# A change to a kernel

A Trainium2 kernel in Tile. Each change is traced through the code before it is run; then its result is given, and at the end why.

## The inputs

From the reference program:

~~~python
D_MODEL = 1024
BATCH = 1
SEQ = 512
DEPTH = 2
N_MIXERS = 2
RMS_EPS = 1e-6
GM_CHUNK = 128
GM_WIDTH = 2 * D_MODEL
GM_GROUPS = 8
GM_GROUP_DIM = GM_WIDTH // GM_GROUPS
RET_QK_DIM = 256
RET_HEADS = D_MODEL // RET_QK_DIM
RET_V_DIM = 2 * D_MODEL // RET_HEADS
RET_CHUNK = 128
ROPE_BASE = 10000.0
D_FF = 4 * D_MODEL
N_A = (DEPTH + 1) // 2
N_B = DEPTH // 2
kernel_name = "hybrid_gmlp_retention_trunk"
_drawn_inputs = setup_inputs
def setup_inputs(seed: int = 0) -> dict:
    key = jax.random.key(seed)
    ks = jax.random.split(key, 16)
    f32 = jnp.float32
    nrm = lambda k, shape, scale: jax.random.normal(k, shape, f32) * scale
    return {
        "x": nrm(ks[0], (BATCH, SEQ, D_MODEL), 1.0),
        "norm_mix_g": 1.0 + nrm(ks[1], (DEPTH, D_MODEL), 0.02),
        "norm_ffn_g": 1.0 + nrm(ks[2], (DEPTH, D_MODEL), 0.02),
        "a_w_in": nrm(ks[3], (N_A, D_MODEL, 2 * GM_WIDTH), D_MODEL ** -0.5),
        "a_b_in": nrm(ks[4], (N_A, 2 * GM_WIDTH), 0.02),
        "a_v_norm_g": 1.0 + nrm(ks[5], (N_A, GM_WIDTH), 0.02),
        "a_w_s": nrm(ks[6], (N_A, GM_GROUPS, GM_CHUNK, GM_CHUNK), GM_CHUNK ** -0.5),
        "a_b_s": 1.0 + nrm(ks[7], (N_A, GM_GROUPS, GM_CHUNK), 0.02),
        "a_w_out": nrm(ks[8], (N_A, GM_WIDTH, D_MODEL), GM_WIDTH ** -0.5),
        "b_w_in": nrm(ks[9], (N_B, D_MODEL, 2 * RET_HEADS * (RET_QK_DIM + RET_V_DIM)), D_MODEL ** -0.5),
        "b_head_norm_g": 1.0 + nrm(ks[10], (N_B, RET_HEADS * RET_V_DIM), 0.02),
        "b_w_out": nrm(ks[11], (N_B, RET_HEADS * RET_V_DIM, D_MODEL), (RET_HEADS * RET_V_DIM) ** -0.5),
        "mlp_w1": nrm(ks[12], (DEPTH, D_MODEL, D_FF), D_MODEL ** -0.5),
        "mlp_w2": nrm(ks[13], (DEPTH, D_FF, D_MODEL), D_FF ** -0.5),
        "final_norm_g": 1.0 + nrm(ks[14], (D_MODEL,), 0.02),
    }
def setup_inputs(seed=0):
    import zlib
    import numpy as np
    out = dict(_drawn_inputs(seed))
    spreads = {}
    factors = {'a_b_in': 2.947,
     'a_v_norm_g': 16.573,
     'a_b_s': 18.127,
     'b_head_norm_g': 147.601,
     'final_norm_g': 23.462,
     'norm_ffn_g': 4.578}
    for name, (base, spread) in spreads.items():
        noise = np.random.default_rng([zlib.crc32(name.encode()), seed]).standard_normal(out[name].shape)
        drawn = base * np.exp(spread * noise) if base else spread * noise
        out[name] = __import__('jax').numpy.asarray(drawn.astype(out[name].dtype))
    for name, factor in factors.items():
        out[name] = (out[name] * factor).astype(out[name].dtype)
    return out
~~~

## The kernel

This version passes the check below. Parts that the changes do not touch are left out, as marked.

~~~python
from contextlib import ExitStack
import numpy as np
import concourse.bass as bass
import concourse.tile as tile
from concourse import mybir
from concourse.masks import make_identity
from concourse._compat import with_exitstack
F32 = mybir.dt.float32
F32R = mybir.dt.float32r
I32 = mybir.dt.int32
AF = mybir.ActivationFunctionType
ALU = mybir.AluOpType
PSUM = bass.MemoryType.PSUM
P = 128
T = 512
D = 1024
KD = D // P
NT = T // P
FF = 4096
GW = 2048
H = 4
DK = 256
DV = 512
EPS = 1e-6
GELU_C = 0.7978845608028654
GELU_K = 0.044715
# ... lines 27 to 37 stand in the diff
        raw = Raw(w[rows[0] : rows[1], c : c + 256].rearrange("(k p) n -> p k n", p=P))
        for i in range(2):
            out.append(Piece(raw, (slice(None), slice(None), slice(i * P, (i + 1) * P)), [P, 8, P]))
    return out
def pieces_t(w, rows, cols, parts=1):
    out = []
    for r in range(rows[0], rows[1], 512):
        raw = Raw(w[r : r + 512, cols[0] : cols[1]].rearrange("(k p) n -> p k n", p=P), parts)
        for i in range(2):
            out.append(Piece(raw, (slice(None), slice(2 * i, 2 * i + 2), slice(None)), [P, 2, 512]))
    return out
def pieces_o(w, rows, cols):
    out = []
    for c in range(cols[0], cols[1], 512):
        raw = Raw(w[rows[0] : rows[1], c : c + 512].rearrange("(k p) n -> p k n", p=P))
        for i in range(2):
            out.append(Piece(raw, (slice(None), slice(None), slice(i * 256, (i + 1) * 256)), [P, 4, 256]))
    return out
@with_exitstack
def trunk(ctx, tc, x, norm_mix_g, norm_ffn_g, a_w_in, a_b_in, a_v_norm_g, a_w_s, a_b_s, a_w_out,
          b_w_in, b_head_norm_g, b_w_out, mlp_w1, mlp_w2, final_norm_g, trig, decay, out):
    nc = tc.nc
# ... lines 60 to 66 stand in the diff
    ahead = {"raws": 2}
    def big(shape, dt, name):
        return bigp.tile(shape, dt, tag="big", name=name)
    def tmp(name, tag, bufs=2):
        return work.tile([P, T], F32, tag=tag, name=name, bufs=bufs)
    def zt(name):
        return tmp(name, "z", 4)
    def z2t(name):
        return tmp(name, "z2", 4)
    def acc(name):
        return psum.tile([P, 512], F32, tag="acc", name=name, bufs=6)
    def mis(name):
        return psum.tile([P, 512], F32, tag="mis", name=name, bufs=2)
    def f32(ap):
        return ap.bitcast(F32)
    ident = keep.tile([P, P], F32, name="ident")
    onesr = keep.tile([P, P], F32R, name="onesr")
    rows = keep.tile([P, P], F32, name="rows")
    rows2 = keep.tile([16, P], F32, name="rows2")
    gT = keep.tile([P, 80], F32, name="gT")
    wide = keep.tile([P, D], F32, name="wide")
    rbc, r2bc = wide[:, 0:T], wide[:, T:D]
    r4 = keep.tile([P, NT], F32, name="r4")
    rh4 = keep.tile([P, NT], F32, name="rh4")
    vgh = keep.tile([P, 16], F32, name="vgh")
    ssqv = keep.tile([P, NT, 4], F32, name="ssqv")
    rs4 = keep.tile([P, NT], F32, name="rs4")
    r2 = keep.tile([P, NT], F32, name="r2")
    ssf = keep.tile([P, NT, 2], F32, name="ssf")
    ms0 = keep.tile([P, NT], F32, name="ms0")
# ... lines 97 to 104 stand in the diff
        norm_mix_g.rearrange("l (k p) -> (l k) p", p=P),
        norm_ffn_g.rearrange("l (k p) -> (l k) p", p=P),
        a_v_norm_g.rearrange("l (k p) -> (l k) p", p=P),
        b_head_norm_g.rearrange("l (k p) -> (l k) p", p=P),
        a_b_in[0:1, 0:GW].rearrange("l (k p) -> (l k) p", p=P),
    ]
    nc.scalar.dma_start(out=rows2, in_=vecs[0])
    nc.scalar.copy(out=onesr, in_=rows)
    MIX, FFN, VG, HG, BU = 0, 16, 32, 48, 64
    order, steps, raws, pending = [], [], [], []
    pos = {"raw": 0, "piece": 0, "low": 0, "done": 0}
    def load_part(r):
        if r.tile is None:
            r.tile = big([P] + list(r.src.shape[1:]), F32, f"raw{raws.index(r)}")
        s = r.src.shape[1] // r.parts
# ... lines 120 to 132 stand in the diff
                nc.gpsimd.dma_start(out=r.tile, in_=src, accum_op=ALU.add)
            pos["raw"] += 1
    def prep_tiles(i):
        p = order[i]
        p.hi = wts.tile(p.shape, F32R, tag="wH", name=f"wH{i}", bufs=4)
        p.lo = wts.tile(p.shape, F32R, tag="wL", name=f"wL{i}", bufs=3)
    def prep(upto, low=None):
# ... lines 140 to 155 stand in the diff
    def advance():
        for g in list(pending):
            if next(g, "end") == "end":
                pending.remove(g)
    def flush():
        while pending:
            advance()
    def refill():
        n = pos["done"]
        prep(n + (LOOK if n >= 4 else 1), n + (LOOK - 1 if n >= 4 else 1))
# ... lines 166 to 173 stand in the diff
    def mm3(ps, ah, al, bh, bl, start, stop, resumed=False):
        for i, (a, b) in enumerate(((ah, bh), (ah, bl), (al, bh))):
            nc.tensor.matmul(ps, lhsT=a, rhs=b, start=start and i == 0, stop=stop and i == 2, skip_group_check=resumed)
    state = {}
# ... lines 178 to 184 stand in the diff
    def squares(k, gcol):
        if k == 0:
            state["ssq"] = tmp(f"ssq{gcol}", "ssq", 1)
            nc.scalar.activation(state["ssq"], xT[k], AF.Square)
        else:
            sq = tmp(f"sq{gcol}_{k}", "sq")
            nc.scalar.activation(sq, xT[k], AF.Square)
            nc.gpsimd.tensor_tensor(out=state["ssq"], in0=state["ssq"], in1=sq, op=ALU.add)
    def rsqrt(dst, a, n, name):
        y, t = [work.tile([P, n], F32, tag=f"rs{i}_{n}", name=f"{name}_{i}", bufs=2) for i in range(2)]
        nc.vector.tensor_scalar(out=t.bitcast(I32), in0=a.bitcast(I32), scalar1=1, scalar2=None, op0=ALU.logical_shift_right)
        nc.vector.tensor_scalar(out=y.bitcast(I32), in0=t.bitcast(I32), scalar1=-1.0, scalar2=float(0x5F3759DF - (1 << 31)), op0=ALU.mult, op1=ALU.add)
        for i in range(3):
            nc.vector.tensor_mul(t, y, y)
            nc.vector.scalar_tensor_tensor(out=t, in0=t, scalar=0.5, in1=a, op0=ALU.mult, op1=ALU.mult)
            nc.vector.scalar_tensor_tensor(out=dst if i == 2 else y, in0=t, scalar=1.5, in1=y, op0=ALU.subtract, op1=ALU.mult)
# ... lines 201 to 205 left out
    def split(src, name, low=nc.vector):
        tag = "uz" if src.shape[1] == T else "small"
        hi, lo = [work.tile(list(src.shape), F32R, tag=tag, name=f"{name}_{i}", bufs=2) for i in range(2)]
        nc.scalar.copy(out=hi, in_=src)
        low.tensor_tensor(out=lo, in0=src, in1=f32(hi), op=ALU.subtract)
        return hi, lo
    def stats(ssq, dst, scale, name):
        hi, lo = split(ssq, f"st_{name}", nc.gpsimd)
        yield
        ps = mis(f"st_{name}")
        nc.tensor.matmul(ps, lhsT=onesr, rhs=hi, start=True, stop=False)
        nc.tensor.matmul(ps, lhsT=onesr, rhs=lo, start=False, stop=True)
        own = tmp(f"own_{name}", "uz")
# ... lines 219 to 226 left out
        for part in split(src, f"sp_{name}"):
# ... lines 228 to 231 left out
        ps = mis(f"bc_{name}")
        nc.tensor.matmul(ps, lhsT=onesr, rhs=d[0], start=True, stop=False)
        nc.tensor.matmul(ps, lhsT=onesr, rhs=d[1], start=False, stop=True)
        nc.scalar.copy(out=dst, in_=ps)
# ... lines 236 to 244 left out
    def mm_o(p, t, ps, bH, bL):
        ts = slice(t * P, (t + 1) * P)
        for k in range(4):
            mm3(ps, p.hi[:, k, ts], p.lo[:, k, ts], bH[:, k, :], bL[:, k, :], k == 0, k == 3)
    def feat(p, bufs, evac, name, behind=None, bank=acc):
        def run(p):
            ps = bank(name)
            mm_f(p, ps, *bufs(), range(8), 7)
            advance()
            refill()
            if behind:
                behind()
            launch(evac(ps))
        step(run, p)
    def feat_late(p, q, evacs, name):
        def run(p, q):
            pa, pb = acc(f"{name}a"), acc(f"{name}b")
            flush()
            for r, ps in ((p, pa), (q, pb)):
                mm_f(r, ps, hH, hL, range(7), 7)
            for r, ps in ((p, pa), (q, pb)):
                mm_f(r, ps, hH, hL, [7], 7)
            advance()
            refill()
            launch(evacs[0](pa))
            launch(evacs[1](pb))
        step(run, p, q)
    def tokens(plist, bufs, evac, name, behind=None, last=None):
        accs = {}
        behind = behind or {}
        def one(i):
            def run(p):
                if i == 0:
                    for n in range(NT):
                        accs[n] = acc(f"{name}_{n}")
                aH, aL = bufs()
                for n in range(NT):
                    s = slice(n * P, (n + 1) * P)
                    for k in range(2):
                        kk = 2 * i + k
                        mm3(accs[n], aH[kk][:, s], aL[kk][:, s], p.hi[:, k, :], p.lo[:, k, :], kk == 0, kk == 7)
                advance()
                refill()
                if i in behind:
                    behind[i]()
                if i == 3:
                    for n in range(NT):
                        launch(evac(n, accs[n]))
            return run
        for i, p in enumerate(plist[:2] if last else plist):
            step(one(i), p)
        if last:
            step(lambda *ps: last(bufs, accs, evac, *ps), *plist[2:])
    def hs():
        return hH, hL
    win = a_w_in[0]
    v_raw, gu, yH, yL, bx = {}, {}, {}, {}, {}
    xr2 = [big([P, 2, NT, 256], F32, f"xr{b}") for b in range(2)]
    xb = x.rearrange("o (n p) d -> p (o n) d", p=P)
    def load_x(b, h=None):
        s = slice(0, 256) if h is None else slice(h * P, (h + 1) * P)
        nc.sync.dma_start(out=xr2[b // 2][:, b % 2, :, s], in_=xb[:, :, b * 256 + s.start : b * 256 + s.stop])
    def load_a():
        bx["v"] = big([P, GW], F32, "bvb")
        nc.sync.dma_start(out=bx["v"], in_=a_b_in[0, GW : 2 * GW].partition_broadcast(P))
        bx["ws"] = big([P, 2, 8, P], F32, "ws")
        nc.sync.dma_start(out=bx["ws"][:, 0], in_=a_w_s[0].rearrange("g t s -> t g s"))
    def columns(src, lo, hi):
        n = hi - lo
        ps = mis(f"g_t{lo}")
        nc.tensor.transpose(ps[:, 0:n], src[0:n, :], ident[0:n, 0:n])
        nc.vector.tensor_copy(gT[:, lo:hi], ps[:, 0:n])
    def x_chunk(k, first=None):
        ps = (mis, acc)[k // 2 % 2](f"xt{k}")
# ... lines 319 to 324 stand in the diff
            first[1]()
            nc.vector.scalar_tensor_tensor(out=hL[k], in0=ps, scalar=g, in1=f32(hH[k]), op0=ALU.mult, op1=ALU.subtract)
            nc.scalar.copy(out=xT[k], in_=ps)
        else:
            nc.scalar.copy(out=xT[k], in_=ps)
            norm_split(k, MIX)
    def ws_prep():
        w = bx["ws"]
        for i in range(2):
            ps = mis(f"wst{i}")
            for g in range(4):
                nc.tensor.transpose(ps[:, g * P : (g + 1) * P], w[:, 0, 4 * i + g, :], ident)
            nc.scalar.copy(out=w[:, 1, 4 * i : 4 * i + 4, :], in_=ps.rearrange("p (g t) -> p g t", t=P))
# ... lines 338 to 340 left out
        nc.gpsimd.tensor_scalar(out=bsh, in0=bsh, scalar1=0.5, scalar2=None, op0=ALU.mult)
        nc.gpsimd.tensor_scalar(out=vgh, in0=gT[:, VG : VG + 16], scalar1=0.5, scalar2=None, op0=ALU.mult)
    def gelu2(dst, z, z2):
        nc.vector.scalar_tensor_tensor(out=z2, in0=z2, scalar=1.0 / GELU_K, in1=z, op0=ALU.add, op1=ALU.mult)
        nc.scalar.activation(z2, z2, AF.Tanh, scale=GELU_C * GELU_K)
        yield
        nc.vector.scalar_tensor_tensor(out=dst, in0=z2, scalar=1.0, in1=z, op0=ALU.add, op1=ALU.mult)
    def evac_v(j):
        def ev(n, ps):
            if n == 0:
                v_raw[j] = big([P, NT, 512], F32, f"v{j}")
            z, z2 = zt(f"vz{j}_{n}"), z2t(f"vs{j}_{n}")
            nc.vector.scalar_tensor_tensor(out=z, in0=ps, scalar=r4[:, n : n + 1], in1=bx["v"][:, j * 512 : (j + 1) * 512], op0=ALU.mult, op1=ALU.add)
            nc.scalar.activation(z2, z, AF.Square)
            yield
            yield from gelu2(v_raw[j][:, n, :], z, z2)
            nc.scalar.activation(z2, v_raw[j][:, n, :], AF.Square, accum_out=ssqv[:, n, j : j + 1])
# ... lines 358 to 370 left out
    def evac_u(f):
        def ev(ps):
            j, c = f // 4, f % 4
            if c == 0:
                gu[j] = big([P, 4, T], F32, f"gu{j}")
            z, z2 = zt(f"uz{f}"), z2t(f"us{f}")
            nc.vector.tensor_mul(z, ps, rbc)
            nc.scalar.activation(z, z, AF.Identity, bias=gT[:, BU + f : BU + f + 1])
            nc.scalar.activation(z2, z, AF.Square)
            yield
            yield from gelu2(gu[j][:, c, :], z, z2)
        return ev
    def gate(f):
        j, c, g = f // 4, f % 4, f // 2
        ps = mis(f"sg{f}")
        for n in range(NT):
            nc.tensor.matmul(ps[:, n * P : (n + 1) * P], lhsT=v_raw[j][:, n, c * P : (c + 1) * P], rhs=bx["ws"][:, 1, g, :], start=True, stop=True)
        def gen():
            if c == 0:
                yH[j] = big([P, 4, T], F32R, f"yH{j}")
                yL[j] = big([P, 4, T], F32R, f"yL{j}")
            s = zt(f"sg{f}")
            nc.vector.scalar_tensor_tensor(
# ... lines 394 to 397 left out
                op0=ALU.mult,
                op1=ALU.add,
            )
            nc.gpsimd.tensor_tensor(out=s, in0=s, in1=gu[j][:, c, :], op=ALU.mult)
            yield
            nc.scalar.copy(out=yH[j][:, c, :], in_=s)
            yield
            nc.vector.tensor_sub(out=yL[j][:, c, :], in0=s, in1=f32(yH[j][:, c, :]))
        launch(gen())
    def evac_x(gcol=None, scaled=False):
        def ev(i, ps):
            if scaled:
                t = tmp(f"xs{i}", "uz")
                nc.vector.tensor_mul(t, ps, r2bc)
                nc.vector.tensor_add(xT[i], xT[i], t)
            else:
                nc.vector.tensor_add(xT[i], xT[i], ps)
# ... lines 415 to 428 stand in the diff
                    if behind:
                        behind()
                ev(2 * i + t, ps)
        step(run, p)
    def nxt(g, times=1):
        return lambda: [next(g, None) for _ in range(times)]
    nrm = norm("mix0")
    vl = [pieces_t(win, (0, D), (GW + 512 * j, GW + 512 * (j + 1)), parts=4 if j == 0 else 1) for j in range(4)]
    accs0 = {}
    def two_chunks(i):
        prep(i + 2)
        for k in (2 * i + 2, 2 * i + 3):
            x_chunk(k)
        for k in (2 * i, 2 * i + 1):
            squares(k, MIX)
    def v0(i):
        def run(p):
            if i == 0:
                for n in range(NT):
                    accs0[n] = acc(f"v0_{n}")
            if i in (1, 2):
                two_chunks(i)
            for k in range(2):
# ... lines 452 to 454 left out
                if i == 3:
                    prep(5 + k)
                    if k == 0:
                        squares(6, MIX)
                        squares(7, MIX)
                    next(nrm)
                wh, wl = p.hi[:, k, :], p.lo[:, k, :]
# ... lines 462 to 501 left out
    do(advance)
    for i in range(4):
        O(1, i, 8 + i)
        if i == 2:
            do(lambda: v_scale(3))
# ... lines 507 to 510 left out
    do(flush)
    for i in range(4):
        O(3, i)
    aH, aL = {}, {}
    def evac_a(q, i):
        def ev(ps):
            b = 2 * q + i // 4
            if i % 4 == 0:
                aH[b] = big([P, 4, T], F32R, f"aH{q}_{i}")
                aL[b] = big([P, 4, T], F32R, f"aL{q}_{i}")
            h, l = aH[b][:, i % 4, :], aL[b][:, i % 4, :]
            r, s = zt(f"r{i}"), z2t(f"rr{i}")
            nc.scalar.activation(r, ps, AF.Relu)
            nc.scalar.activation(s, r, AF.Square)
            nc.vector.tensor_mul(h, r, r)
            yield
            nc.vector.tensor_sub(out=l, in0=s, in1=f32(h))
        return ev
    def acts(q):
# ... lines 530 to 563 stand in the diff
    tab, qk, vv, pp, oo, gt = {}, {}, {}, {}, {}, {}
    POFF = [0, 512, 896, 1152]
    def load_b():
        tab["t"] = big([P, 4, T], F32, "trg")
        nc.sync.dma_start(out=tab["t"][:, 0:2, :], in_=trig)
        tab["d"] = big([P, H, T], F32, "dec")
        nc.sync.dma_start(out=tab["d"], in_=decay)
    def trig_scaled():
        for i in range(2):
            nc.vector.tensor_mul(tab["t"][:, 2 + i, :], tab["t"][:, i, :], rbc)
    def rope(h, which, pa, pb):
        cos, sin = tab["t"][:, 2, :], tab["t"][:, 3, :]
        if which == 0:
            qk[h] = (big([P, 4, T], F32R, f"qkH{h}"), big([P, 4, T], F32R, f"qkL{h}"))
        m = [zt(f"m{h}{which}{i}") for i in range(4)]
# ... lines 579 to 582 left out
        nc.gpsimd.tensor_tensor(out=m[0], in0=m[0], in1=m[1], op=ALU.subtract)
        nc.gpsimd.tensor_tensor(out=m[2], in0=m[2], in1=m[3], op=ALU.add)
        yield
        for i, mm in ((0, m[0]), (1, m[2])):
            hi, lo = qk[h][0][:, 2 * which + i, :], qk[h][1][:, 2 * which + i, :]
            nc.scalar.copy(out=hi, in_=mm)
            nc.vector.tensor_sub(out=lo, in0=mm, in1=f32(hi))
    def qk_unit(h, behind=None):
        behind = behind or {}
        for which in range(2):
            c0 = (QW, KW)[which] + h * DK
            pl = pieces_f(bw, (0, D), (c0, c0 + DK))
            got = []
            def evac(ps, which=which, got=got):
                got.append(ps)
                return rope(h, which, *got) if len(got) == 2 else iter(())
            for i in range(2):
                feat(pl[i], hs, evac, f"qk{h}{which}{i}", behind.get(2 * which + i))
    def evac_vv(h):
        def ev(n, ps):
            if n == 0:
                vv[h] = (big([P, NT, DV], F32R, f"vvH{h}"), big([P, NT, DV], F32R, f"vvL{h}"))
            hi, lo = vv[h][0][:, n, :], vv[h][1][:, n, :]
            nc.scalar.activation(hi, ps, AF.Copy, scale=r4[:, n : n + 1])
            nc.vector.scalar_tensor_tensor(out=lo, in0=ps, scalar=r4[:, n : n + 1], in1=f32(hi), op0=ALU.mult, op1=ALU.subtract)
            return iter(())
        return ev
    def scores(h, j):
# ... lines 611 to 614 left out
        ps = mis(f"sc{h}{j}")
# ... lines 616 to 618 left out
        def gen():
            pm = tmp(f"pm{h}{j}", "sq")
            hi, lo = pp[h][0][:, POFF[j] : POFF[j] + n], pp[h][1][:, POFF[j] : POFF[j] + n]
# ... lines 622 to 626 left out
    def av(h, c):
# ... lines 628 to 630 left out
        ph, pl = pp[h]
        ps = mis(f"av{h}{c}")
# ... lines 633 to 666 left out
    def evac_g(h, c):
        def ev(ps):
            if c == 0:
                gt[h] = big([P, 4, T], F32, f"gt{h}")
            z, s = zt(f"gz{h}{c}"), z2t(f"gs{h}{c}")
            nc.vector.tensor_mul(z, ps, rbc)
            nc.scalar.activation(s, z, AF.Sigmoid)
            yield
            nc.vector.tensor_mul(gt[h][:, c, :], z, s)
        return ev
    def v_unit(h, behind=None):
        tokens(pieces_t(bw, (0, D), (VW + h * DV, VW + (h + 1) * DV)), hs, evac_vv(h), f"vv{h}", behind)
    def g_unit(h, behind):
        pl = pieces_f(bw, (0, D), (GWT + h * DV, GWT + (h + 1) * DV))
        for i in range(4):
            feat(pl[i], hs, evac_g(h, i), f"g{h}_{i}", behind.get(i))
    def o_unit(h, gcol=None, behind=None):
        behind = behind or {}
        pl = pieces_o(b_w_out[0], (h * DV, (h + 1) * DV), (0, D))
# ... lines 686 to 701 left out
    o_unit(0, behind=finish_head(1))
# ... lines 703 to 712 left out
        ps = mis(f"tt{c}{n}")
        for k in range(4):
            nc.tensor.transpose(ps[:, k * P : (k + 1) * P], xT[4 * c + k][:, n * P : (n + 1) * P], ident)
        nc.scalar.copy(out=xtok[c][:, n, :], in_=ps)
    nrm_f1 = norm("ffn1")
    def s2():
        next(nrm_f1, None)
        nc.vector.tensor_mul(r2, r4, r4)
    def evac_last(q, c):
        def ev(n, ps):
            xv = xtok[c][:, n, :]
            nc.vector.scalar_tensor_tensor(out=xv, in0=ps, scalar=r2[:, n : n + 1], in1=xv, op0=ALU.mult, op1=ALU.add)
            if q == 3:
                nc.scalar.activation(tmp(f"fsq{c}{n}", "sq"), xv, AF.Square, accum_out=ssf[:, n, c : c + 1])
                if c == 0:
                    nc.vector.tensor_scalar(out=ms0[:, n : n + 1], in0=ssf[:, n, 0:1], scalar1=1.0 / D, scalar2=EPS, op0=ALU.mult, op1=ALU.add)
                nc.gpsimd.tensor_tensor(out=xv, in0=xv, in1=wide[:, 512 * c : 512 * (c + 1)], op=ALU.mult)
            return iter(())
# ... lines 731 to 752 left out
    def ends(bufs, accs, evac, *ps):
        aH, aL = bufs()
# ... lines 755 to 777 left out
    def evac_n(q, i):
        def ev(ps):
            b = 2 * q + i // 4
            if i % 4 == 0:
                aF[b] = big([P, 4, T], F32, f"aF{q}_{i}")
            a = aF[b][:, i % 4, :]
            if "rbc" in state:
                r = zt(f"r{i}")
                nc.vector.scalar_tensor_tensor(out=r, in0=ps, scalar=0.0, in1=rbc, op0=ALU.max, op1=ALU.mult)
                nc.scalar.activation(a, r, AF.Square)
                return
            nc.scalar.activation(a, ps, AF.Relu)
            while "rbc" not in state:
                yield
            nc.vector.tensor_mul(a, a, rbc)
            nc.scalar.activation(a, a, AF.Square)
            yield
        return ev
    def seven(q):
        w = mlp_w2[1]
        def part(i, j):
            r, c = 1024 * q + 512 * i, 512 * j
            return w[r : r + 512, c : c + 512].rearrange("(k p) n -> p k n", p=P)
        t1 = Raw(part(0, 0), adds=[part(0, 1)])
        t2 = Raw(part(1, 1), adds=[part(1, 1)], over=t1)
        t4 = Raw(part(1, 0), adds=[part(1, 0)], over=t2)
        wraws = [Raw(part(0, 0)), t1, Raw(part(1, 0)), t2, Raw(part(1, 1)), Raw(part(0, 1), adds=[part(1, 1)]), t4]
        pl = [[Piece(r, (slice(None), slice(2 * i, 2 * i + 2), slice(None)), [P, 2, 512]) for i in range(2)] for r in wraws]
        lo_t, hi_t = slice(0, T // 2), slice(T // 2, T)
        sums, parts, banks = {}, {}, {}
        def block(h, ts, c):
            return aF[2 * q + h][:, 2 * c : 2 * c + 2, ts]
        def half(v):
            return v.rearrange("p (k t) -> p k t", t=T // 2)
        def make(s):
            def src(c):
# ... lines 814 to 828 left out
            for c in range(2):
                v = src(c)
                hi, lo = sp[:, 0, 2 * c : 2 * c + 2, :], sp[:, 1, 2 * c : 2 * c + 2, :]
# ... lines 832 to 836 left out
        def one(s, i):
            def run(p):
                bk = BANK[s]
                if i == 0 and s in FIRST:
                    banks[bk] = [acc(f"sm{q}{bk}{t}") for t in range(2)]
                sp = parts[s]
                for t in range(2):
                    ts = slice(t * P, (t + 1) * P)
                    for k in range(2):
                        kk = 2 * i + k
                        mm3(banks[bk][t], sp[:, 0, kk, ts], sp[:, 1, kk, ts], p.hi[:, k, :], p.lo[:, k, :], s in FIRST and kk == 0, kk == 3, True)
                advance()
                refill()
                if i == 0 and s < 6:
                    make(s + 1)
                if i == 1:
                    (m, n), op = OUT[s]
                    for t in range(2):
                        xv = xtok[n][:, 2 * m + t, :]
                        nc.vector.tensor_tensor(out=xv, in0=xv, in1=banks[bk][t], op=op)
            return run
        return (lambda: make(0)), [lambda s=s: [step(one(s, i), pl[s][i]) for i in range(2)] for s in range(7)]
    def got_rbc():
        next(nrm_f1, None)
        state["rbc"] = True
    tt = {2: [(0, 0), (0, 1)], 3: [(0, 2)], 4: [(0, 3)], 5: [(1, 0)], 6: [(1, 1)], 7: [(1, 2), (1, 3)]}
    norms = {2: nxt(nrm_f1), 3: s2, 4: nxt(nrm_f1), 5: got_rbc}
    def behind_up0(i):
        for a in tt.get(i, []):
            to_tokens(*a)
        if i in norms:
            norms[i]()
    def load_gain():
        nc.sync.dma_start(out=wide, in_=final_norm_g.partition_broadcast(P))
        nc.vector.tensor_scalar_mul(wide, wide, 0.125)
    pl = pieces_f(mlp_w1[1], (0, D), (0, 1024))
    do(lambda: ahead.update(raws=4))
    feat_late(pl[0], pl[1], (evac_n(0, 0), evac_n(0, 1)), "up10")
    for i in range(2, 8):
        feat(pl[i], hs, evac_n(0, i), f"up10_{i}", lambda i=i: behind_up0(i))
    for q in range(3):
        pl = pieces_f(mlp_w1[1], (0, D), (1024 * (q + 1), 1024 * (q + 2)))
        first, products = seven(q)
        do(first)
        for i in range(8):
            feat(pl[i], hs, evac_n(q + 1, i) if q < 2 else evac_a(3, i), f"up1{q + 1}_{i}", bank=mis)
            if i < 7:
                products[i]()
    do(load_gain)
    down_t(3)
    for h in range(2):
        load_x(0, h)
        load_part(raws[0])
    load_x(1)
# ... lines 891 to 897 stand in the diff
    load_a()
    warm = mis("warm")
    for _ in range(5):
        nc.tensor.matmul(warm[:, 0:P], lhsT=ident, rhs=ident, start=True, stop=True)
    columns(rows2, 0, 16)
# ... lines 903 to 911 stand in the diff
        fn(*ps)
        refill()
        if pos["done"] >= 100 and not loaded_b:
            load_b()
            loaded_b = True
    flush()
_INS = ["x", "norm_mix_g", "norm_ffn_g", "a_w_in", "a_b_in", "a_v_norm_g", "a_w_s", "a_b_s", "a_w_out",
        "b_w_in", "b_head_norm_g", "b_w_out", "mlp_w1", "mlp_w2", "final_norm_g"]
_OUTS = [((1, T, D), "float32")]
def _tables():
    f = np.float32
    lin = np.arange(DK // 2, dtype=f) * f(1.0 / (DK // 2 - 1))
    lin[-1] = 1.0
    inv = f(1.0) / np.power(10000.0, lin.astype(np.float64)).astype(f)
    ang = (np.arange(T, dtype=f)[:, None] * inv[None, :]).astype(np.float64)
    trig = np.stack([np.cos(ang).T, np.sin(ang).T], axis=1).astype(f)
    lg = np.log((f(1.0) - f(2.0) ** (f(-5.0) - np.arange(H, dtype=f))).astype(f)).astype(np.float64)
    diff = np.arange(T)[None, :] - np.arange(P)[:, None]
# ... lines 930 to 932 left out
def kernel(**inputs):
# ... lines 934 to 940 left out
    for name, a in given:
        a = np.ascontiguousarray(a)
        arrays[f"in_{name}_dram"] = a
        args.append(nc.dram_tensor(f"in_{name}_dram", a.shape, mybir.dt.from_np(a.dtype), kind="ExternalInput").ap())
    for i, (shape, dtype) in enumerate(_OUTS):
        dt = mybir.dt.from_np(np.dtype(dtype))
        args.append(nc.dram_tensor(f"out_{i}_dram", shape, dt, kind="ExternalOutput").ap())
# ... lines 948 to 952 left out
~~~

## The check

Each version is built for the chip and then run in the instruction-level simulator with its race detector on. The run must end, and the outputs must be finite and agree with the reference within bounds. A version can fail by a data race, a semaphore race, a deadlock, NaN or inf, wrong values, a read of memory that it has not written, or a refusal by the build. The simulator fills memory that was never written with NaN and refuses most reads of bytes that still belong to an earlier tile. Tile gives a tile its slot at its first write; tiles of one tag take their slots in the order in which the code first writes them, while other ready work may be reordered; a deadlock over slots is found when the kernel is built. The race detector takes semaphore waits and drains, with what follows from them, as order. Queue order serves between TensorE's matmuls and transposes, except in the row-tile case below; on another engine it does not order a compute instruction's write after an earlier compute instruction's read, whatever the distance. It also counts as data races, when nothing orders them, two engines on one PSUM bank and 32-partition quadrant, reads included; two matmuls from different row tiles of one tiling mode into one bank and quadrant; and two Pool instructions in which different Q7 cores both read or both write the same 16 partitions, the cores being counted from each operand's start partition. A wait on an engine's compute instruction covers its earlier compute instructions. Most reads of SBUF or PSUM bytes last written under another tensor's name are refused, padding included.

## Change 1, to the kernel above

~~~diff
--- before.py
+++ after.py
@@ -27,11 +27,12 @@
 class Raw:
     def __init__(self, src, parts=1, adds=(), over=None):
         self.src, self.parts, self.tile, self.done = src, parts, None, 0
-        self.adds, self.over, self.split = adds, over, 0
+        self.adds, self.over, self.split, self.uses = adds, over, 0, 0
 class Piece:
-    def __init__(self, raw, view, shape):
-        self.raw, self.view, self.shape = raw, view, shape
-        self.hi = self.lo = None
+    def __init__(self, raw, view, shape, raws=(), make=None, over=None):
+        self.raws, self.view, self.shape = [raw, *raws], view, shape
+        self.make, self.over = make, over
+        self.src = self.hi = self.lo = None
 def pieces_f(w, rows, cols):
     out = []
     for c in range(cols[0], cols[1], 256):
@@ -60,7 +61,7 @@
     ctx.enter_context(tc.manual_schedule())
     keep = ctx.enter_context(tc.tile_pool(name="keep", bufs=1))
     wts = ctx.enter_context(tc.tile_pool(name="wts", bufs=3))
-    bigp = ctx.enter_context(tc.tile_pool(name="bigp", bufs=14))
+    bigp = ctx.enter_context(tc.tile_pool(name="bigp", bufs=18))
     work = ctx.enter_context(tc.tile_pool(name="work", bufs=2))
     psum = ctx.enter_context(tc.tile_pool(name="psum", bufs=6, space=PSUM))
     LOOK = 3
@@ -97,8 +98,7 @@
     keep.tile([P, 320], F32, name="fill")
     xT2 = [big([P, 4, T], F32, f"xT{b}") for b in range(2)]
     xT = [xT2[k // 4][:, k % 4, :] for k in range(KD)]
-    hH = [keep.tile([P, T], F32R, name=f"hH{k}") for k in range(KD)]
-    hL = [keep.tile([P, T], F32R, name=f"hL{k}") for k in range(KD)]
+    hH, hL = [None] * KD, [None] * KD
     make_identity(nc, ident)
     nc.gpsimd.memset(rows, 1.0)
     vecs = [
@@ -120,13 +120,15 @@
         i = r.done
         nc.sync.dma_start(out=r.tile[:, i * s : (i + 1) * s, :], in_=r.src[:, i * s : (i + 1) * s, :])
         r.done += 1
-    def load_raws(upto):
-        while pos["raw"] < min(upto, len(raws)):
+    def load_raws():
+        while pos["raw"] < len(raws):
             r = raws[pos["raw"]]
             if r.over is not None:
-                if r.over.split < 2:
+                if r.over.split < r.over.uses:
                     return
                 r.tile, r.done = r.over.tile, r.parts
+            elif sum(1 for x in raws[: pos["raw"]] if x.over is None and x.split < x.uses) >= ahead["raws"]:
+                return
             while r.done < r.parts:
                 load_part(r)
             for src in r.adds:
@@ -140,16 +142,25 @@
         low = upto if low is None else low
         while pos["piece"] < min(upto, len(order)):
             p = order[pos["piece"]]
-            load_raws(raws.index(p.raw) + ahead["raws"])
+            if p.over is not None:
+                lower(order.index(p.over) + 1)
+            while any(raws.index(r) >= pos["raw"] for r in p.raws):
+                load_raws()
+                if any(raws.index(r) >= pos["raw"] for r in p.raws):
+                    lower(pos["low"] + 1)
             prep_tiles(pos["piece"])
-            nc.scalar.copy(out=p.hi, in_=p.raw.tile[p.view])
+            p.src = p.make() if p.make else p.raws[0].tile[p.view]
+            nc.scalar.copy(out=p.hi, in_=p.src)
             pos["piece"] += 1
+        lower(low)
+    def lower(low):
         while pos["low"] < min(low, len(order)):
             p = order[pos["low"]]
-            nc.vector.tensor_sub(out=p.lo, in0=p.raw.tile[p.view], in1=f32(p.hi))
-            p.raw.split += 1
+            nc.vector.tensor_sub(out=p.lo, in0=p.src, in1=f32(p.hi))
+            for r in p.raws:
+                r.split += 1
             pos["low"] += 1
-            load_raws(raws.index(p.raw) + ahead["raws"])
+            load_raws()
     def launch(g):
         if next(g, "end") != "end":
             pending.append(g)
@@ -166,8 +177,9 @@
     def step(fn, *ps):
         for p in ps:
             order.append(p)
-            if p.raw not in raws:
-                raws.append(p.raw)
+            raws.extend(r for r in p.raws if r not in raws)
+            for r in p.raws:
+                r.uses += 1
         steps.append((fn, ps))
     def do(fn):
         step(lambda: fn())
@@ -178,7 +190,13 @@
     def norm_chunk(k, gcol):
         norm_split(k, gcol)
         squares(k, gcol)
+    def fresh_h(k):
+        if k % 4 == 0:
+            for h, n in ((hH, "hH"), (hL, "hL")):
+                t = big([P, 4, T], F32R, f"{n}{k}")
+                h[k : k + 4] = [t[:, i, :] for i in range(4)]
     def norm_split(k, gcol):
+        fresh_h(k)
         g = gT[:, gcol + k : gcol + k + 1]
         nc.vector.tensor_scalar_mul(hH[k], xT[k], g)
         nc.vector.scalar_tensor_tensor(out=hL[k], in0=xT[k], scalar=g, in1=f32(hH[k]), op0=ALU.mult, op1=ALU.subtract)
@@ -319,6 +337,7 @@
         for n in range(NT):
             nc.tensor.transpose(ps[:, n * P : (n + 1) * P], xr2[k // 4][:, k // 2 % 2, n, (k % 2) * P : (k % 2 + 1) * P], ident)
         if first:
+            fresh_h(k)
             g = gT[:, MIX + k : MIX + k + 1]
             first[0]()
             nc.vector.tensor_scalar_mul(hH[k], ps, g)
@@ -415,14 +434,15 @@
             if gcol is not None:
                 norm_chunk(i, gcol)
         return ev
-    def out_piece(p, i, h, name, gcol=None, before=None, behind=None):
-        ev = evac_x(gcol)
+    def out_piece(p, i, h, name, gcol=None, before=None, behind=None, act=None, bank=acc, scaled=False):
+        ev = evac_x(gcol, scaled)
+        hi, lo = act or (yH, yL)
         def run(p):
             if before:
                 before()
             for t in range(2):
-                ps = acc(f"{name}{h}_{i}{t}")
-                mm_o(p, t, ps, yH[h], yL[h])
+                ps = bank(f"{name}{h}_{i}{t}")
+                mm_o(p, t, ps, hi[h], lo[h])
                 if t == 1:
                     advance()
                     refill()
@@ -530,34 +550,151 @@
         def get():
             return tuple([d[j][:, c, :] for j in (2 * q, 2 * q + 1) for c in range(4)] for d in (aH, aL))
         return get
-    def up(l, q, behind=None, late=False):
-        pl = pieces_f(mlp_w1[l], (0, D), (1024 * q, 1024 * (q + 1)))
+    HT = T // 2
+    hb, sums = {}, {}
+    def half(v):
+        return v.rearrange("p (k t) -> p k t", t=HT)
+    def halves(gcol):
+        hn = [big([P, 4, T], F32, f"hn{gcol}_{c}") for c in range(2)]
+        def part(c, j, l):
+            return hn[c][:, 2 * j : 2 * j + 2, l * HT : (l + 1) * HT]
+        for c in range(2):
+            for j in range(2):
+                for u in range(2):
+                    k = 4 * j + 2 * c + u
+                    nc.vector.scalar_tensor_tensor(out=hn[c][:, 2 * j + u, :], in0=xT[k], scalar=gT[:, gcol + k : gcol + k + 1], in1=rbc, op0=ALU.mult, op1=ALU.mult)
+                yield
+        def block(name, c, v, sign=1.0):
+            if c == 0:
+                hb[name] = big([P, 2, 4, HT], F32R, f"hb{gcol}_{name}")
+            hi, lo = [hb[name][:, i, 2 * c : 2 * c + 2, :] for i in range(2)]
+            if sign == 1.0:
+                nc.scalar.copy(out=hi, in_=v)
+                nc.vector.tensor_sub(out=lo, in0=v, in1=f32(hi))
+            else:
+                nc.scalar.activation(hi, v, AF.Copy, scale=sign)
+                nc.vector.scalar_tensor_tensor(out=lo, in0=v, scalar=sign, in1=f32(hi), op0=ALU.mult, op1=ALU.subtract)
+        for c in range(2):
+            block("n11", c, part(c, 0, 0), -1.0)
+            yield
+        for c in range(2):
+            nc.vector.tensor_sub(out=part(c, 0, 0), in0=part(c, 0, 0), in1=part(c, 0, 1))
+            block("t1", c, part(c, 0, 0))
+            yield
+        for c in range(2):
+            nc.vector.tensor_add(out=part(c, 0, 0), in0=part(c, 0, 0), in1=part(c, 1, 1))
+            block("t2", c, part(c, 0, 0))
+            yield
+        for c in range(2):
+            block("21", c, part(c, 1, 0))
+            yield
+        for c in range(2):
+            nc.vector.tensor_sub(out=part(c, 0, 1), in0=part(c, 0, 1), in1=part(c, 1, 1))
+            block("t3", c, part(c, 0, 1))
+            yield
+        for c in range(2):
+            block("22", c, part(c, 1, 1))
+            yield
+        for c in range(2):
+            nc.vector.tensor_sub(out=part(c, 1, 0), in0=part(c, 1, 0), in1=part(c, 0, 0))
+            block("t4", c, part(c, 1, 0))
+            yield
+    def seven_f(w, c0, evac, name):
+        f = [Raw(w[:, c0 + 256 * i : c0 + 256 * (i + 1)].rearrange("(k p) n -> p k n", p=P)) for i in range(2)]
+        def part(i, j):
+            return f[i].tile[:, 4 * j : 4 * j + 4, :]
+        def add(slot, a, b):
+            def make():
+                if "t" not in sums:
+                    sums["t"] = big([P, 2, 4, HT], F32, "sums")
+                t = sums["t"][:, slot]
+                nc.vector.tensor_add(out=t, in0=part(*a), in1=t if b is None else part(*b))
+                return t
+            return make
+        def piece(i, j):
+            return Piece(f[i], (slice(None), slice(4 * j, 4 * j + 4), slice(None)), [P, 4, HT])
+        def total(a, b, slot=0, over=None):
+            return Piece(f[0], None, [P, 4, HT], raws=[f[1]], make=add(slot, a, b), over=over)
+        s1 = total((1, 0), (1, 1))
+        s2 = total((0, 0), None, over=s1)
+        s4 = total((0, 1), None, over=s2)
+        plan = [("a", piece(0, 0), "n11"), ("c", s1, "t1"), ("a", s2, "t2"), ("b", piece(0, 1), "21"),
+                ("a", total((0, 0), (1, 0), 1), "t3"), ("c", s4, "22"), ("a", piece(1, 1), "t4")]
+        banks, kept = {}, {}
+        def snap(key, bank, scale=1.0):
+            kept[key] = z2t(f"{name}{key}")
+            nc.scalar.activation(kept[key], banks[bank], AF.Copy, scale=scale)
+        def quarter(i, l, bank, key, op):
+            z = zt(f"{name}z{i}{l}")
+            nc.vector.tensor_tensor(out=z, in0=banks[bank], in1=kept[key], op=op)
+            launch(evac(i, l, z, False))
+        then = [lambda: snap("s", "a", -1.0), lambda: snap("e", "c"), lambda: snap("v", "a"),
+                lambda: quarter(0, 0, "b", "s", ALU.add), lambda: quarter(1, 1, "a", "e", ALU.subtract),
+                lambda: quarter(0, 1, "c", "v", ALU.subtract), lambda: launch(evac(1, 0, banks["a"], True))]
+        def one(n):
+            bank, _, hname = plan[n]
+            def run(p):
+                first = bank not in banks
+                if first:
+                    banks[bank] = acc(f"{name}{bank}")
+                h = hb[hname]
+                for u in range(2):
+                    us = slice(u * P, (u + 1) * P)
+                    for k in range(4):
+                        mm3(banks[bank][:, u * HT : (u + 1) * HT], p.hi[:, k, us], p.lo[:, k, us], h[:, 0, k, :], h[:, 1, k, :],
+                            first and u == 0 and k == 0, k == 3, True)
+                advance()
+                refill()
+                then[n]()
+            return run
+        return [lambda n=n: step(one(n), plan[n][1]) for n in range(7)]
+    def evac_a7(b):
+        def ev(i, l, v, in_psum):
+            if b not in aH:
+                aH[b] = big([P, 4, T], F32R, f"aH{b}")
+                aL[b] = big([P, 4, T], F32R, f"aL{b}")
+            h, lo = [d[b][:, 2 * i : 2 * i + 2, l * HT : (l + 1) * HT] for d in (aH, aL)]
+            r, s = zt(f"ar{b}{i}{l}") if in_psum else v, z2t(f"as{b}{i}{l}")
+            nc.scalar.activation(r, v, AF.Relu)
+            nc.scalar.activation(s, r, AF.Square)
+            nc.vector.tensor_mul(h, half(r), half(r))
+            yield
+            nc.vector.tensor_sub(out=lo, in0=half(s), in1=f32(h))
+        return ev
+    def down_b(b, gcol=None, scaled=False, behind=None):
+        pl = pieces_o(mlp_w2[0], (512 * b, 512 * (b + 1)), (0, D))
         behind = behind or {}
-        i = 0
-        if late:
-            feat_late(pl[0], pl[1], (evac_a(q, 0), evac_a(q, 1)), f"up{l}{q}")
-            i = 2
-        while i < 8:
-            feat(pl[i], hs, evac_a(q, i), f"up{l}{q}_{i}", behind.get(i))
-            i += 1
-    def down(l, q, gcol=None):
-        pl = pieces_f(mlp_w2[l], (1024 * q, 1024 * (q + 1)), (0, D))
-        ev = evac_x(gcol, True)
-        do(flush)
-        for i in range(8):
-            def evac(ps, i=i):
-                ev(i, ps)
-                return iter(())
-            feat(pl[i], acts(q), evac, f"dn{l}{q}_{i}")
+        return [lambda i=i: out_piece(pl[i], i, b, "dn", gcol, act=(aH, aL), bank=mis, scaled=scaled, behind=behind.get(i)) for i in range(4)]
     nrm_f0 = norm("ffn0", square=True)
-    up(0, 0, {2: nxt(nrm_f0), 3: nxt(nrm_f0, 2), 5: nxt(nrm_f0)}, late=True)
-    up(0, 1)
-    down(0, 0)
-    up(0, 2)
-    down(0, 1)
-    up(0, 3)
-    down(0, 2)
-    down(0, 3, gcol=MIX + 8)
+    h7 = halves(FFN)
+    pl = pieces_f(mlp_w1[0], (0, D), (0, 1024))
+    feat_late(pl[0], pl[1], (evac_a(0, 0), evac_a(0, 1)), "up00")
+    do(nxt(nrm_f0))
+    for i in (2, 3):
+        feat(pl[i], hs, evac_a(0, i), f"up00_{i}", nxt(nrm_f0))
+    do(flush)
+    do(lambda: ahead.update(raws=3))
+    dn = down_b(0, scaled=True, behind={0: nxt(h7, 2), 1: nxt(h7, 2), 2: nxt(h7)})
+    for i in range(4):
+        feat(pl[4 + i], hs, evac_a(0, 4 + i), f"up00_{4 + i}", nxt(nrm_f0) if i == 0 else nxt(h7, 2 if i < 3 else 1))
+        dn[i]()
+    do(flush)
+    do(lambda: ahead.update(raws=4))
+    dn = down_b(1, scaled=True, behind={0: nxt(h7, 3), 1: nxt(h7, 3)})
+    for b in range(2, 8):
+        x7 = seven_f(mlp_w1[0], 512 * b, evac_a7(b), f"up0{b}")
+        for m in "d0d1xxd2xxd3xxx" if b == 2 else "xxd0xxd1xxd2xd3":
+            if m == "x":
+                x7.pop(0)()
+                if b == 2 and len(x7) == 6:
+                    do(nxt(h7, 3))
+            elif m != "d":
+                dn[int(m)]()
+        dn = down_b(b, gcol=MIX + 8 if b == 7 else None)
+    do(lambda: (flush(), sums.clear(), hb.clear()))
+    do(lambda: ahead.update(raws=2))
+    for d in dn:
+        d()
     bw = b_w_in[0]
     QW, KW, VW, GWT = 0, H * DK, 2 * H * DK, 2 * H * DK + H * DV
     nrm1 = norm("mix1")
@@ -891,7 +1028,7 @@
     load_part(raws[0])
     load_part(raws[0])
     load_x(2)
-    load_raws(2)
+    load_raws()
     load_x(3)
     for i in range(1, 5):
         nc.sync.dma_start(out=rows[(i - 1) * 16 : i * 16, :], in_=vecs[i])
@@ -903,9 +1040,9 @@
     prep_tiles(0)
     for k in range(2):
         p = order[0]
-        x_chunk(k, [lambda: nc.scalar.copy(out=p.hi[:, k, :], in_=p.raw.tile[:, k, :]),
-                    lambda: nc.vector.tensor_sub(out=p.lo[:, k, :], in0=p.raw.tile[:, k, :], in1=f32(p.hi[:, k, :]))])
-    pos["piece"] = pos["low"] = 1
+        x_chunk(k, [lambda: nc.scalar.copy(out=p.hi[:, k, :], in_=p.raws[0].tile[:, k, :]),
+                    lambda: nc.vector.tensor_sub(out=p.lo[:, k, :], in0=p.raws[0].tile[:, k, :], in1=f32(p.hi[:, k, :]))])
+    pos["piece"] = pos["low"] = raws[0].split = 1
     loaded_b = False
     for fn, ps in steps:
         pos["done"] += len(ps)
~~~

### Trace

1. Hunks, in order.
- Raw gains `uses`. Piece gains a list `raws`, plus `make`, `over` and `src`.
- `bigp` goes from 14 to 18 slots. hH/hL leave `keep` and become four "big" tiles.
- `load_raws` is gated by the count of unfinished raws. `lower` is split out of `prep`.
- `step` counts uses. `fresh_h` is called from `norm_split` and `x_chunk`.
- `out_piece` takes `act`, `bank` and `scaled`.
- The layer-0 FFN is rewritten with `halves`, `seven_f`, `evac_a7`, `down_b` and a new step order.
- The prologue adapts: `load_raws()`, `p.raws[0]`, `raws[0].split = 1`.

2. Space. The removed keep tiles are 16 × 512 × 4 B = 32 KiB per partition. The four added slots are 4 × 8 KiB = 32 KiB. New big tiles are [4,512] or [2,4,256] at 4 B, 8 KiB each. Net growth is zero.

3. Does `fresh_h` keep the readers valid? `h[k : k + 4] = ...` changes the lists in place, and `hs()` returns those lists. At k=0 `x_chunk` with `first` allocates, k=1..3 write the same tiles, and k=4 allocates through `norm_split`. Every slice is written before its matmul. Closed by the slice assignment.

4. Prologue. `raws[0]` comes from `parts=4`, and two parts are loaded by hand. With `pos["raw"]` 0, `load_raws()` finishes it and loads a second, since `ahead["raws"]` is 2. Each v raw has two pieces. Piece 0 is prepared by hand and `split = 1` accounts for it.

5. Are the shared sums overwritten too early? s1 writes `sums["t"][:, 0]`. s2 has `over=s1`, so `lower(order.index(p.over) + 1)` emits s1's lo before s2's add. s4 does the same with s2. Slot 1 is rewritten seven products later, when its lo has long been emitted. Within a block, slot 0 is closed by the `over` line.

6. Algebra of the seven products. A_ij is output half i, k half j; B_jl is k half j, token half l.
- Bank a starts as -A00·B00, and s = A00·B00.
- c = (A10+A11)(B00-B01) = e.
- a adds (A00+A10+A11)(B00-B01+B11), giving v.
- b + s = A00·B00 + A01·B10, quarter (0,0).
- a adds (A00+A10)(B01-B11); a - e = A10·B01 + A11·B11, quarter (1,1).
- c adds (A00+A01+A10+A11)·B11; c - v = A00·B01 + A01·B11, quarter (0,1).
- a adds A11(B10-B00+B01-B11), giving A10·B00 + A11·B10, quarter (1,0).
The identities hold for a correct B. The layout holds too: `k = 4 * j + 2 * c + u` lands at position 2c+u of half j.

7. PSUM flags. Each of banks a, b and c gets its start only with `first and u == 0 and k == 0`. By the Trainium skill's PSUM page that clears the whole 2 KiB bank's bits over the written quadrants, so u=1 overwrites on clear bits and later groups add. This is the intended use. The snapshots are reads of partial sums, which that page allows when synchronised.

8. z2 slots. kept s, e and v plus `as` for (0,0) make four, the number of buffers. s dies in quarter (0,0), and e in quarter (1,1) before the next `as`. No cycle.

9. Big slots in the steady FFN phase: xT 2, hb 7, sums 1, raws 4, and aH/aL of two blocks 4, which is 18. In the transition, at dn[2] of block 0: xT 2, hH/hL 4, aH/aL 4, hn 2, hb 4, raws 3, which is 19. Is that a cycle? The fourth hb can wait for hH/hL, last read by feat 7. That feat's weight piece had already been copied and lowered before the refill just before, so TensorE reaches those matmuls without the new hb. The wait resolves. The late `seven` phase may touch 19 as well (t4 sits outside the count), but sp4 is freed by matmuls whose weights are ready. Lines there are left out; no cycle shows.

10. Does `halves` read the right xT? B must be the normalised FFN input, that is xT before any down contribution. hn is built by the first two `next(h7)` calls: c=0 reads `in0=xT[k]` for k = 0, 1, 4, 5, and c=1 for k = 2, 3, 6, 7.

The first call: feat 4 (i=0) uses `nxt(nrm_f0)`, not h7. Then `dn[0]()` runs, with `behind={0: nxt(h7, 2), ...}`.

Inside `out_piece.run` for i=0:
- t=0: `mm_o`; no branch; `ev(2 * i + t, ps)` = ev(0).
- t=1: `mm_o`, `advance()`, `refill()`, `behind()`, then ev(1).

With `scaled=True`, ev(0) executes `nc.vector.tensor_mul(t, ps, r2bc)` and `nc.vector.tensor_add(xT[i], xT[i], t)` at once; `ev` is no generator. So xT[0] already holds block 0's down output when `behind()` makes h7 read it. xT[1] is still clean, because ev(1) follows; k = 2..7 are clean as well.

11. Consequence. `hn[0][:, 0, :]` = (x + down part)·g·rbc for the first 128 features. It enters B00, and B01 as well, since both token halves lie in that row. All of blocks b = 2..7, three quarters of the layer-0 FFN, are computed from it. `norm_ffn_g` is scaled by 4.578 and the activation is squared, so block 0's output is not small beside xT. Tile sees an ordinary read after write and orders it, so no race is reported and all values stay finite.

12. Could something earlier have saved a copy? hH holds the un-normalised product, but `halves` does not use it. Nothing printed calls h7 before dn[0]. The step 10 finding stands.

13. rbc and r2bc: `nrm_f0` gets four nexts (do, feats 2, 3, 4) before dn[0], the same four as before the change, so both should be ready. The norm's body is left out.

14. Weighing. Certain on every schedule: xT[0] is read after ev(0), giving finite wrong values. Only possible: a slot cycle at the tight counts of step 9, which would be met at build time, but every wait traced there resolves. The forecast is an output mismatch.

Verdict before the run: it gives wrong values (chance of passing: 5 in 100).

### Result

The version deadlocked.

~~~text
DeadlockException: Deadlock detected!
Tile aL6_4501 (needed by I-4533, InstTensorTensor from kernel.py::662) is waiting for a slot of tag 'big' of pool 'bigp' (bufs=18); all of that tag's slots are held by aH5_4122, aH6_4500, aL5_4123, dec_4199, hb16_21_2835, hb16_22_2883, hb16_n11_2628, hb16_t1_2668, hb16_t2_2716, hb16_t3_2841, hb16_t4_2924, raw47_4160, raw49_4270, raw50_4464, sums_2829, trg_4197, xT0_87, xT1_88.
If the tiles on a line above must be live at the same time, raise bufs= for their tag or give some of them another tag.
  line 1085, in kernel: with _tile.TileContext(nc) as tc:
~~~

## Trying a fix

`aL6` finds 18 slots held: `xT` 2, `hb16` 7, `sums` 1, raws 47, 49 and 50, `aH5`, `aL5`, `aH6`, and `trg`, `dec`. Without the tables that point needs 17, `aL6` included; with them 19. `load_b` still fires at `pos["done"] >= 100`. Layer A has 48 pieces. The old FFN added 64, so 100 came twelve before its end; the new one adds 8 + 32 + 42 = 82, so 100 falls inside block 5's products. The tables' readers lie in layer 1, while `raw47`, `hb` and `sums` await later products: no slot comes free. Loading must follow the last product, number 125; 126 is block 6's last down piece. More slots would cost space. Step 10's early update of `xT[0]` remains, so `hn[0]` must read `xT[0]` before `dn[0]` changes it.

~~~diff
--- before.py
+++ after.py
@@ -675,7 +675,9 @@
     do(flush)
     do(lambda: ahead.update(raws=3))
-    dn = down_b(0, scaled=True, behind={0: nxt(h7, 2), 1: nxt(h7, 2), 2: nxt(h7)})
+    dn = down_b(0, scaled=True, behind={1: nxt(h7, 2), 2: nxt(h7)})
     for i in range(4):
         feat(pl[4 + i], hs, evac_a(0, 4 + i), f"up00_{4 + i}", nxt(nrm_f0) if i == 0 else nxt(h7, 2 if i < 3 else 1))
+        if i == 0:
+            do(nxt(h7, 2))
         dn[i]()
     do(flush)
@@ -1049,5 +1051,5 @@
         fn(*ps)
         refill()
-        if pos["done"] >= 100 and not loaded_b:
+        if pos["done"] >= 126 and not loaded_b:
             load_b()
             loaded_b = True
~~~

At 126 every product has been issued, so `hb` and `sums` can be released without waiting for the tables, and layer 1 starts after 130. Both `hn` tiles are now written after the fourth `nrm_f0` step and before `xT[0]` changes; the later `h7` steps keep their order. The main risk is slots in layer 1, where `t2` and `t4` reuse a raw's tile outside the gate's count and left-out lines hold further tiles. A pass is likelier than not. Chance of passing: 70 in 100.

The patched version passed the check.

The run confirms the patched version as a whole in the simulator; it was not run on a chip. It cures the deadlock, and the printed code supports the `xT[0]` move, though no run tested either alone. The forecast's "Both `hn` tiles are now written" is wrong: two steps fill `hn[0]`, and `hn[1]` follows behind feat 5, still clean. "Loading must follow the last product" is stricter than the slot limit asks: block 7 reads each `hb` tile for the last time in one of its products, so slots come free before number 125. No earlier trigger was tried. That the tables' readers are in layer 1, and that layer A has 48 pieces, rests partly on left-out lines. Room to prefetch the tables is given up, and 126 must be recounted whenever pieces change.

## Why change 1 failed

The rule is the slot limit: a load that takes slots of a shared tag and holds them for a later phase must leave enough slots, from its first write to its last read, for all the tiles that the work in between needs live at once. Here the tables found slots when they were loaded, and it was block 6's `aL6` that found none. What protected the load before was a lighter phase at piece 100: hb and `sums` did not exist, and hH/hL sat in `keep`. There xT 2, raws 2, two quarters of aH/aL 8 and the tables 2 made 14, the old limit.

The trace in hindsight. Step 9 went wrong. Its sum "xT 2, hb 7, sums 1, raws 4, and aH/aL of two blocks 4, which is 18" equals the limit, yet it left out the tables. The load's trigger is printed, and so are `big([P, 4, T], F32, "trg")` and the `dec` tile, but the trace never asks when they load. The step spent its care on the transition instead, and step 14 repeated that every traced wait resolves.

The transition count was wrong too. `halves` yields once per (c, j), so hn takes four nexts. At dn[2] of block 0 nine nexts have run and three hb tiles exist, which makes 18 and not 19.

Step 4 miscounts the prologue, without effect on the result: the loop over `h` loads two parts of `raws[0]` and the two calls before `load_x(2)` load the other two, so `load_raws()` finds that raw complete and only loads the second.

Steps 10 and 11 describe a second fault that the printed code supports, but no run showed it: the failing version was never built, and the patched version mends it together with the deadlock. Step 10 is wrong, though, that two nexts build hn: the two behind dn[0] read k = 0, 1 and then 4, 5, and k = 2, 3, 6, 7 follow behind feat 5, still clean. The forecast of an output mismatch was wrong because a build deadlock comes earlier.

To carry over. When a change adds long-lived tiles to a shared tag, count every holder at the tightest point, including loads fired by a piece counter, and recompute where that counter now falls.
